# A change to a kernel

A Trainium2 kernel in Tile. Each change is traced through the code before it is run; then its result is given, and at the end why.

## The inputs

From the reference program:

~~~python
D_MODEL = 2048
BATCH = 1
SEQ = 256
DEPTH = 2
GRID_W = 64
CTX_LEN = 256
N_MIXERS = 2
N_LRU = (DEPTH + 1) // 2
N_ATT = DEPTH // 2
LRU_WIDTH = D_MODEL
LRU_BLOCKS = 16
LRU_BLOCK = LRU_WIDTH // LRU_BLOCKS
LRU_C = 8.0
CONV_W = 4
CONV_PAD = (2, 1)
ATT_HEAD_DIM = 64
ATT_HEADS = D_MODEL // (2 * ATT_HEAD_DIM)
ATT_V_DIM = 2 * ATT_HEAD_DIM
ATT_WIDTH = ATT_HEADS * ATT_V_DIM
ROPE_FREQS = ATT_HEAD_DIM // 4
ROPE_BASE = 10000.0
Q_BLOCK = 128
EPS = 1e-6
D_MIX = D_MODEL
SGU_WIDTH = D_MIX // 2
SGU_GROUPS = 8
SGU_GROUP_DIM = SGU_WIDTH // SGU_GROUPS
CHUNK = 128
ATTN_WIDTH = D_MIX - SGU_WIDTH
HEAD_DIM = 128
N_Q_HEADS = ATTN_WIDTH // HEAD_DIM
N_KV_HEADS = 2
KV_WIDTH = N_KV_HEADS * HEAD_DIM
ROPE_THETA = 10000.0
SPLIT_POINTS = (
    SGU_WIDTH,
    2 * SGU_WIDTH,
    3 * SGU_WIDTH,
    3 * SGU_WIDTH + ATTN_WIDTH,
    3 * SGU_WIDTH + ATTN_WIDTH + KV_WIDTH,
    3 * SGU_WIDTH + ATTN_WIDTH + 2 * KV_WIDTH,
)
KV_START = SPLIT_POINTS[3]
def setup_inputs(seed=0):
    out = dict(first_inputs(seed))
    for name, value in second_inputs(seed + 1).items():
        if name != "x":
            out[name + "_2"] = value
    return out
def setup_inputs(seed=0):
    import zlib
    import numpy as np
    out = dict(_drawn_inputs(seed))
    spreads = {}
    factors = {'lru_conv_b': 2.991,
     'lru_gate_b': 8.0,
     'att_q_norm': 8.0,
     'att_k_norm': 8.0,
     'att_lambda': 8.0,
     'att_subln': 5.278,
     'ctx_2': 6.038,
     'norm_w_2': 8.0,
     'b_mod_2': 7.638,
     'b_sgu_2': 8.0,
     'v_norm_w_2': 8.0,
     'q_norm_w_2': 8.0,
     'k_norm_w_2': 8.0}
    for name, (base, spread) in spreads.items():
        noise = np.random.default_rng([zlib.crc32(name.encode()), seed]).standard_normal(out[name].shape)
        drawn = base * np.exp(spread * noise) if base else spread * noise
        out[name] = __import__('jax').numpy.asarray(drawn.astype(out[name].dtype))
    for name, factor in factors.items():
        out[name] = (out[name] * factor).astype(out[name].dtype)
    return out
~~~

## The kernel

This version passes the check below. Parts that the changes do not touch are left out, as marked.

~~~python
import math
from contextlib import ExitStack
import numpy as np
import concourse.bass as bass
import concourse.tile as tile
from concourse import mybir
from concourse._compat import with_exitstack
F32 = mybir.dt.float32
F32R = mybir.dt.float32r
AF = mybir.ActivationFunctionType
ALU = mybir.AluOpType
AX = mybir.AxisListType
PSUM = bass.MemoryType.PSUM
DRAM = bass.MemoryType.DRAM
P = 128
D = 2048
KT = D // P
T = 512
CTX = slice(0, 256)
LAT = slice(256, 512)
EPS = 1e-6
GELU_C = math.sqrt(2.0 / math.pi)
M1 = [(1, 2), (2, 1), (2, 0)], 76
M2 = [(2, 2), (3, 1)], 46
M3 = [(3, 2)], 36
AHEAD = 3
class Net:
    WB = 4
    RB = 7
    def __init__(self, ctx, tc, a, out):
        self.ctx, self.tc, self.nc, self.a, self.out = ctx, tc, tc.nc, a, out
        pool = lambda name, **k: ctx.enter_context(tc.tile_pool(name=name, **k))
        self.const = pool("const", bufs=1)
        self.act = pool("act", bufs=KT)
        self.wp = pool("wp", bufs=1)
        self.msc = pool("msc", bufs=1)
        self.dram = pool("dram", bufs=1, space=DRAM)
        self.pacc = pool("pacc", bufs=4, space=PSUM)
        self.paux = pool("paux", bufs=3, space=PSUM)
        self.pmod = pool("pmod", bufs=1, space=PSUM)
        self.n = 0
        self.xd = self.dram.tile([4, P, 4, T], F32, tag="xd", name="xd")
        self.modv, self.ab = {}, {}
        self.raw0, self.nraw, self.sqs = None, 0, []
        self.clock, self.bg = 0.0, []
        self.mq, self.rate, self.credit = iter(()), 0.0, 0.0
    def nm(self, s):
        self.n += 1
        return f"{s}_{self.n}"
    def mm(self, out, x, y, start, stop):
        self.nc.tensor.matmul(out, x, y, start=start, stop=stop)
        n = 1
        for d in y.shape[1:]:
            n *= d
        self.clock += max(n, 64) / 2400.0 * (1 if x.dtype == F32R else 4)
    def tr(self, out, x):
        self.nc.tensor.transpose(out, x, self.ident)
        self.clock += 0.11
    def spawn(self, gen, delay=0.0):
        self.bg.append([self.clock + delay, gen])
    def step(self):
        for e in list(self.bg):
            if e[0] <= self.clock:
                dt = next(e[1], None)
                if dt is None:
                    self.bg.remove(e)
                else:
                    e[0] = self.clock + dt
    def drain(self, until=lambda: False):
        while self.bg and not until():
            self.clock = max(self.clock, min(e[0] for e in self.bg))
            self.step()
    def hp(self, off=2500):
        return self.tc.high_priority(offset=off)
    def aux(self):
        return self.paux.tile([P, 512], F32, tag="aux", name=self.nm("aux"))
    def more_raw(self, pool):
        self.raw0 = lambda: pool.tile([P, 2, 512], F32, tag="raw0", name=self.nm("raw0"), bufs=8)
    def raw(self):
        if self.raw0 is not None:
            self.nraw += 1
            if self.nraw % 15 < 8:
                return self.raw0()
        return self.wp.tile([P, 2, 512], F32, tag="raw", name=self.nm("raw"), bufs=self.RB)
    def consts(self):
        nc, a, c = self.nc, self.a, self.const
        def ld(name, shape, src):
            t = c.tile(shape, F32, name=name)
            nc.scalar.dma_start(out=t, in_=src)
            return t
# ... lines 91 to 98 left out
        rt = self.wp.tile([P, 4, P], F32, tag="whi", name="rows", bufs=self.WB)
# ... lines 100 to 108 left out
        self.ones = c.tile([P, P], F32, name="ones")
        nc.gpsimd.memset(self.ones, 1.0)
        self.epow = c.tile([P, 32], F32, name="epow")
        nc.gpsimd.memset(self.epow, -0.5)
        self.ebase = c.tile([P, 32], F32, name="ebase")
        nc.gpsimd.memset(self.ebase, math.e)
        self.eps = c.tile([P, 1], F32, name="eps")
        nc.gpsimd.memset(self.eps, EPS)
        self.sc = []
        for b in range(2):
            t = c.tile([P, KT, 32], F32, name=f"sc{b}")
# ... lines 120 to 122 left out
        for i in range(4):
            ps = self.aux()
            self.tr(ps[:, :P], rt[:, i])
            vt = c.tile([P, P], F32, name=f"vec{i}")
            nc.vector.tensor_copy(vt, ps[:, :P])
            self.vec.append(vt)
            if i == 0:
                th = c.tile([P, 64], F32, name="thc")
# ... lines 131 to 139 left out
        self.modb = [v1[:, 0:48], v1[:, 48:96], v2[:, 0:48], v2[:, 48:96]]
# ... lines 141 to 145 left out
        for l in range(4):
            self.modv[l] = c.tile([P, 48, 2], F32, name=f"modv{l}")
            self.ab[l] = c.tile([P, KT, 2], F32, name=f"amul{l}")
    def mod_w(self, l):
        return self.a["mod_w"][l] if l < 2 else self.a["w_mod_2"][l - 2]
    def mod_mm(self, ps, sc, rt, start, stop):
        for g in range(4):
            self.nc.tensor.matmul(ps[32 * g:32 * g + 32, :], sc[g], rt[g], start=start, stop=stop)
        self.clock += 0.9
    def mod_chunk(self, l, ch, ps):
        nc = self.nc
        W, sc = self.mod_w(l), self.sc[l // 2]
# ... lines 158 to 161 left out
        ms = self.msc.tile([P, 512], F32, tag="ms", name=self.nm("ms"))
# ... lines 163 to 165 left out
        p2 = self.aux()
        for j in range(4):
            self.mm(p2[:, 2 * j:2 * j + 2], ms[:, j * P:(j + 1) * P], self.sel, True, True)
        mv = self.modv[l][:, 4 * ch:4 * ch + 4, :]
# ... lines 170 to 177 left out
    def mod_part(self, l, part):
        nc = self.nc
        W, sc = self.mod_w(l), self.sc[l // 2]
        ps = self.pmod.tile([P, 512], F32, tag="mod", name=self.nm("mod"))
        for kt in range(KT):
            rt = []
            for h in range(2):
                x = self.raw()
                c0 = part * D + 1024 * h
                nc.sync.dma_start(out=x.rearrange("p g n -> p (g n)"), in_=W[kt * P:(kt + 1) * P, c0:c0 + 1024])
                rt += [x[:, 0], x[:, 1]]
            self.mod_mm(ps, [sc[:, kt, :]] * 4, rt, kt == 0, kt == KT - 1)
            if kt < KT - 1:
                yield
        ms = self.msc.tile([P, 512], F32, tag="ms", name=self.nm("ms"))
        with self.hp():
            nc.scalar.activation(ms, ps, AF.Copy)
        yield
        p2 = self.pmod.tile([P, 512], F32, tag="mod", name=self.nm("mod"))
        for j in range(4):
            self.tr(p2[:, j * P:(j + 1) * P], ms[:, j * P:(j + 1) * P])
        k = 16 * part
        mv = self.modv[l][:, k:k + 16, :]
        with self.hp(90000):
            for c in range(2):
                nc.vector.tensor_tensor(
                    mv[:, :, c].rearrange("p (g j) -> p g j", j=4),
                    p2.rearrange("p (j g r) -> p r g j", g=4, r=32)[:, c],
                    self.modb[l][:, k:k + 16].rearrange("p (g j) -> p g j", j=4), op=ALU.add)
        if part == 1:
            nc.vector.scalar_tensor_tensor(
                self.ab[l], mv, 1.0, self.normg[l].unsqueeze(2).to_broadcast([P, 16, 2]),
                op0=ALU.add, op1=ALU.mult)
        yield
    def mod_dve(self, pool, l, part, conds=(0, 1), half=(0, 1)):
        nc = self.nc
        W, sc = self.mod_w(l), self.sc[l // 2]
        self.more_raw(pool)
        for h in half:
            acc = pool.tile([P, len(conds), 1024], F32, tag="macc", name=self.nm("macc"))
            xs = []
            for kt in range(KT + AHEAD):
                if kt < KT:
                    x = self.raw().rearrange("p g n -> p (g n)")
                    c0 = part * D + 1024 * h
                    nc.sync.dma_start(out=x, in_=W[kt * P:(kt + 1) * P, c0:c0 + 1024])
                    xs.append(x)
                kt -= AHEAD
                if kt < 0:
                    continue
                x = xs.pop(0)
                for i, c in enumerate(conds):
                    if kt == 0:
                        nc.vector.tensor_scalar(acc[:, i], x, sc[:, kt, c:c + 1], None, op0=ALU.mult)
                    else:
                        nc.vector.scalar_tensor_tensor(acc[:, i], x, sc[:, kt, c:c + 1], acc[:, i],
                                                       op0=ALU.mult, op1=ALU.add)
                yield
            ps = self.pmod.tile([P, 512], F32, tag="mod", name=self.nm("mod"))
            for i in range(2 * len(conds)):
                nc.tensor.matmul(ps[32 * i:32 * i + 32, :], self.ones[:, 0:32],
                                 acc[:, i // 2, 512 * (i % 2):512 * (i % 2) + 512], start=True, stop=True)
            self.clock += 0.9
            n = 64 * len(conds)
            ms = self.msc.tile([P, 512], F32, tag="ms", name=self.nm("ms"))
            with self.hp():
                nc.scalar.activation(ms[:n], ps[:n], AF.Copy)
            yield
            p2 = self.pmod.tile([P, 512], F32, tag="mod", name=self.nm("mod"))
            for j in range(4):
                nc.tensor.transpose(p2[:, j * n:(j + 1) * n], ms[:n, j * P:(j + 1) * P], self.ident[:n, :n])
            self.clock += 0.44
            k = 16 * part + 8 * h
            pv = p2[:, :4 * n].rearrange("p (j i g r) -> p r i g j", j=4, g=2, r=32)[:, 0]
            with self.hp(90000):
                for i, c in enumerate(conds):
                    nc.vector.tensor_tensor(
                        self.modv[l][:, k:k + 8, c].rearrange("p (g j) -> p g j", j=4), pv[:, i],
                        self.modb[l][:, k:k + 8].rearrange("p (g j) -> p g j", j=4), op=ALU.add)
            yield
    def mod_queue(self, parts, ticks):
        def gen():
            for p in parts:
                if isinstance(p, tuple):
                    yield from self.mod_part(*p)
                else:
                    yield from p
        n = sum(18 if isinstance(p, tuple) else 36 for p in parts)
        self.mq, self.rate, self.credit = gen(), n / ticks / 4, 0.0
    def tick(self):
        self.credit += self.rate
        while self.credit >= 1.0 - 1e-9:
            self.credit -= 1.0
            next(self.mq, None)
    def fill(self, n):
        for _ in range(n):
            next(self.mq, None)
    def mod_flush(self):
        for _ in self.mq:
            pass
    def shift(self, l, kt, cond):
        return self.modv[l][:, kt, cond:cond + 1]
    def gate(self, l, kt, cond):
        return self.modv[l][:, 32 + kt, cond:cond + 1]
    def scale(self, l, kt, cond):
        return self.ab[l][:, kt, cond:cond + 1]
    def split(self, dst_hi, dst_lo, src):
        nc = self.nc
        nc.scalar.activation(dst_hi, src, AF.Copy)
        nc.vector.tensor_tensor(dst_lo, src, dst_hi.bitcast(F32), op=ALU.subtract)
    def rows(self, W, kt, c0):
        rt = self.raw()
        self.nc.sync.dma_start(
            out=rt, in_=W[kt * P:(kt + 2) * P, c0:c0 + 512].rearrange("(k p) n -> p k n", p=P))
        return [rt[:, 0], rt[:, 1]]
    def weights(self, W, kc, c0):
        rt = self.rows(W, 4 * kc, c0) + self.rows(W, 4 * kc + 2, c0)
        for h in range(4):
            hi = self.wp.tile([P, 512], F32R, tag="whi", name=self.nm("whi"), bufs=self.WB)
            lo = self.wp.tile([P, 512], F32R, tag="wlo", name=self.nm("wlo"), bufs=self.WB)
            with self.hp(100000):
                self.split(hi, lo, rt[h])
            yield hi, lo
    def gemm(self, W, c0, outs, acts, order=(0, 1, 2, 3), pre=None, spare=0):
        ps = [self.aux() if i < spare else self.pacc.tile([P, 512], F32, tag="acc", name=self.nm("acc"))
              for i in range(len(outs))]
        n = 0
        for kc in order:
            if pre is not None:
                pre(kc)
            ws = self.weights(W, kc, c0)
            for i in range(4):
                ah, al = acts(4 * kc + i)
                if pre is None:
                    self.tick()
                wh, wl = next(ws)
                for p, o in zip(ps, outs):
                    if o[0] == "cm":
                        _, j, lo, hi = o
                        s = slice(j * P, (j + 1) * P)
                        trip = [(wh[:, s], ah[:, lo:hi]), (wh[:, s], al[:, lo:hi]), (wl[:, s], ah[:, lo:hi])]
                        dst = p[:, :hi - lo]
                    else:
                        s = slice(o[1] * P, (o[1] + 1) * P)
                        trip = [(ah[:, s], wh), (ah[:, s], wl), (al[:, s], wh)]
                        dst = p
                    for q, (x, y) in enumerate(trip):
                        self.mm(dst, x, y, n == 0 and q == 0, n == 15 and q == 2)
                    self.step()
                n += 1
        return ps
    def new_act(self):
        return (self.act.tile([P, T], F32R, tag="ah", name=self.nm("ah")),
                self.act.tile([P, T], F32R, tag="al", name=self.nm("al")))
    def to_acts(self, zs, s):
        cache = {}
        def get(kt):
            if kt not in cache:
                self.drain(lambda: zs[kt] is not None)
                zh, zl = self.new_act()
                self.split(zh[:, s], zl[:, s], zs[kt])
                cache[kt] = zh, zl
            return cache[kt]
        return get
    def square_in(self, pool, k, x):
        nc = self.nc
        if k == 0:
            self.acc = pool.tile([P, T], F32, tag="sqacc", name=self.nm("sqacc"))
            nc.scalar.activation(self.acc, x, AF.Square)
            return
        s = pool.tile([P, T], F32, tag="sq", name=self.nm("sq"), bufs=4)
        nc.scalar.activation(s, x, AF.Square)
        if k < 12:
            nc.vector.tensor_tensor(self.acc, self.acc, s, op=ALU.add)
        else:
            self.sqs.append(s)
    def rstd_bcast(self, pool, ss):
        with self.hp(200000):
            r = self.rsqrt(pool, ss, 4, 1.0 / D, EPS)
        self.fill(1)
        p2 = self.aux()
        for t in range(4):
            self.mm(p2[:, t * P:(t + 1) * P], r[:, t:t + 1].to_broadcast([P, P]), self.ident, True, True)
        return p2
    def rstd(self, pool):
        ps = self.aux()
        sqs, self.sqs = [self.acc] + self.sqs, []
        for i, s in enumerate(sqs):
            for t in range(4):
                self.mm(ps[:, 4 * i + t:4 * i + t + 1], s[:, t * P:(t + 1) * P], self.ones[:, 0:1], True, True)
            if i % 2 == 0:
                self.fill(1)
        ss = pool.tile([P, 4], F32, name=self.nm("ss"))
        with self.hp(200000):
            self.nc.vector.tensor_reduce(ss, ps[:, 0:20].rearrange("p (i t) -> p t i", t=4), axis=AX.X, op=ALU.add)
        rb = self.rstd_bcast(pool, ss)
        self.fill(2)
        return rb
    def rsqrt(self, pool, src, n, mul, add):
        nc = self.nc
        v = pool.tile([P, n], F32, tag=f"rs{n}", name=self.nm("rs"), bufs=3)
        nc.vector.tensor_scalar(v, src, mul, add, op0=ALU.mult, op1=ALU.add)
        r = pool.tile([P, n], F32, tag=f"rr{n}", name=self.nm("rr"), bufs=3)
        nc.gpsimd.tensor_tensor(r, v, self.epow[:, :n], op=ALU.pow)
        return r
    def modulate(self, pool, l, kt, x, rb):
        nc = self.nc
        ah, al = self.new_act()
        t = pool.tile([P, T], F32, tag="ht", name=self.nm("ht"), bufs=3)
        nc.vector.tensor_tensor(t, x, rb, op=ALU.mult)
        for cond, s in ((1, CTX), (0, LAT)):
            nc.scalar.activation(ah[:, s], t[:, s], AF.Identity,
                                 bias=self.shift(l, kt, cond), scale=self.scale(l, kt, cond))
            nc.vector.tensor_scalar(t[:, s], t[:, s], self.scale(l, kt, cond), self.shift(l, kt, cond),
                                    op0=ALU.mult, op1=ALU.add)
        nc.vector.tensor_tensor(al, t, ah.bitcast(F32), op=ALU.subtract)
        return ah, al
    def x_tile(self, pool):
        return pool.tile([P, 4, T], F32, tag="x", name=self.nm("x"), bufs=4)
# ... lines 397 to 413 left out
    def spill(self, xs, s):
        for g in range(4):
            self.nc.scalar.dma_start(out=self.xd[g, :, :, s], in_=xs[g][:, :, s])
    def unspill(self, x, g, s):
        (self.nc.sync if g > 1 else self.nc.scalar).dma_start(out=x[:, :, s], in_=self.xd[g, :, :, s])
    def next_acts(self, l, xp, xs, spill, mods):
        self.mod_flush()
        self.mod_queue(*mods)
        rb = self.rstd(xp)
        acts = [self.modulate(xp, l, k, xs[k // 4][:, k % 4], rb) for k in range(KT)]
        self.spill(xs, spill)
        self.raw0 = None
        return lambda kt: acts[kt]
    def w_out(self, l, W, ps, acts, xs, order, s, fin):
        nc = self.nc
        for g in range(4):
            if g < 3:
                self.unspill(xs[g + 1], g + 1, s)
            if g:
                ps = self.gemm(W, g * 512, self.cm(s), acts, order, spare=3 if g % 2 and s.start == 0 else 0)
            with self.hp(200000 if g == 3 else 2500):
                for j in (3, 0, 1, 2) if g == 1 and s.start == 0 else range(4):
                    k = 4 * g + j
                    x = xs[g][:, j]
                    for cond, cs in ((1, CTX), (0, LAT)):
                        if cs.start < s.start:
                            continue
                        po = ps[j][:, cs.start - s.start:cs.stop - s.start]
                        nc.vector.scalar_tensor_tensor(x[:, cs], po, self.gate(l, k, cond), x[:, cs],
                                                       op0=ALU.mult, op1=ALU.add)
                    fin(k)
    @staticmethod
    def cm(s):
        return [("cm", j, s.start, s.stop) for j in range(4)]
    def lru_consts(self, pool):
        nc = self.nc
        t = [pool.tile([P, 32], F32, name=f"lc{i}") for i in range(6)]
        e, z, z2, acc, sp, m = t
# ... lines 452 to 461 left out
        nc.vector.scalar_tensor_tensor(acc, acc, 1.0, z, op0=ALU.add, op1=ALU.mult)
        nc.vector.tensor_scalar(m, m, 0.0, None, op0=ALU.max)
        nc.vector.scalar_tensor_tensor(sp, acc, 2.0, m, op0=ALU.mult, op1=ALU.add)
        self.sp_a = pool.tile([P, 32], F32, name="sp_a")
        nc.vector.tensor_scalar(self.sp_a, sp, -4.0, None, op0=ALU.mult)
        self.sp_t = pool.tile([P, 32], F32, name="sp_t")
        nc.vector.tensor_scalar(self.sp_t, sp, 2.0, None, op0=ALU.mult)
        self.hgb = pool.tile([P, 64], F32, name="hgb")
        nc.vector.tensor_scalar(self.hgb, self.gateb, 0.5, None, op0=ALU.mult)
    def layer0(self):
        nc, a, tc = self.nc, self.a, self.tc
        W, Wo = a["lru_w_in"][0], a["lru_w_out"][0]
        ALL = slice(0, T)
        with tc.tile_pool(name="x0", bufs=1, reuse_waits="tile") as xp:
# ... lines 476 to 486 left out
            ss = xp.tile([P, 4, 2], F32, name="ss0")
            for i, rt in enumerate(rts):
                tt, q = divmod(i, 2)
                sq = xp.tile([P, 1024], F32, tag="sq0", name=self.nm("sq"))
# ... lines 491 to 501 left out
            def mods():
                for kc in range(4):
                    ps = self.pmod.tile([P, 512], F32, tag="mod", name=self.nm("mod")), self.aux()
                    yield from self.mod_chunk(0, 4 + kc, ps[0])
                    yield from self.mod_chunk(0, kc, ps[1])
                    for k in range(4 * kc, 4 * kc + 4):
                        acts.append(self.modulate(xp, 0, k, xs[kc][:, k % 4], rb))
                    yield
            bg = mods()
            def pre(kc):
                while len(acts) < 4 * kc + 4:
                    next(bg)
                self.bg = [[0.0, (0.0 for _ in bg)]]
# ... lines 515 to 517 left out
        acts = acts.__getitem__
        with tc.tile_pool(name="l0", bufs=1, reuse_waits="tile") as lp:
            self.lru_consts(lp)
            self.up = []
            for i in range(4):
                u = lp.tile([P, 2, 259], F32, name=f"upad{i}")
                nc.gpsimd.memset(u, 0.0)
                self.up.append(u)
            zs, zdone = [None] * KT, [None] * KT
            self.mod_queue([(0, 2), (1, 1)], 31)
            for g in range(4):
                if g:
                    ps = self.gemm(W, g * 512, self.cm(ALL), acts)
                self.spawn(self.lru_group(lp, g, ps, zs), 0.0)
                self.step()
                ps2 = self.gemm(W, 2048 + g * 512, self.cm(ALL), acts)
                self.drain(lambda: zs[4 * g + 3] is not None)
                for j in range(4):
                    kt = 4 * g + j
                    t = lp.tile([P, T], F32, tag=("tg", "xc")[j // 2], name=self.nm("tg"), bufs=2)
                    self.silu2(t, ps2[j])
                    nc.vector.scalar_tensor_tensor(zs[kt], zs[kt], 0.5, t, op0=ALU.mult, op1=ALU.mult)
                    zdone[kt] = zs[kt]
            self.drain()
            acts = self.to_acts(zdone, ALL)
            ps = self.gemm(Wo, 0, self.cm(ALL), acts)
        with tc.tile_pool(name="x1", bufs=1, reuse_waits="tile") as xp:
            xs = [self.x_tile(xp) for _ in range(4)]
            self.unspill(xs[0], 0, ALL)
            self.mod_flush()
            self.mod_queue([self.mod_dve(xp, 1, 0)], 12)
            self.w_out(0, Wo, ps, acts, xs, (0, 1, 2, 3), ALL,
                       lambda k: self.square_in(xp, k, xs[k // 4][:, k % 4]))
            return self.next_acts(1, xp, xs, LAT, M1)
    def lru_group(self, lp, g, ps, zs):
# ... lines 553 to 555 left out
        gw, xcs, bufs = {}, {}, {}
        def evac(j):
            with self.hp():
                nc.scalar.activation(us[j][:, :, 2:258], ps[j].rearrange("p (s t) -> p s t", s=2), AF.Copy)
        def conv(j):
            kt = 4 * g + j
            u = us[j]
            xc = lp.tile([P, T], F32, tag="xc", name=self.nm("xc"), bufs=2)
            xc2 = xc.rearrange("p (s t) -> p s t", s=2)
            with self.hp():
# ... lines 566 to 570 left out
                xh = lp.tile([P, T], F32R, tag="xch", name=self.nm("xch"), bufs=2)
                xl = lp.tile([P, T], F32R, tag="xcl", name=self.nm("xcl"), bufs=1)
# ... lines 573 to 575 left out
        def begin(jp):
            rt = self.raw().rearrange("p a (b n e) -> p (a b) n e", b=2, e=P)
            for dg in range(4):
                n = 4 * g + 2 * jp
                nc.sync.dma_start(out=rt[:, dg], in_=gsrc[:, dg, n:n + 2, :])
            for jj in range(2):
                gh = lp.tile([P, 4, P], F32R, tag="gh", name=self.nm("gh"), bufs=2)
                gl = lp.tile([P, 4, P], F32R, tag="gl", name=self.nm("gl"), bufs=2)
                self.split(gh, gl, rt[:, :, jj])
                gw[2 * jp + jj] = gh, gl
            bufs[jp] = [[lp.tile([P, 2, T], F32, tag=f"{s}{d}", name=self.nm(s)) for d in range(2)]
                        for s in ("at", "th", "bx")]
        def gates(j, d):
# ... lines 589 to 594 left out
            for gi in range(2):
# ... lines 596 to 601 left out
                t = lp.tile([P, T], F32, tag="tg", name=self.nm("tg"), bufs=2)
# ... lines 603 to 609 left out
        def scans(jp):
# ... lines 611 to 615 left out
            for jj in range(2):
                kt = 4 * g + 2 * jp + jj
                z = lp.tile([P, T], F32, tag="z", name=self.nm("z"), bufs=KT)
                nc.vector.tensor_tensor_scan(z, at[0][:, jj], bx[0][:, jj], 0.0, op0=ALU.mult, op1=ALU.add)
                hb = bx[0][:, jj]
                A, B = at[1][:, jj], bx[1][:, jj]
# ... lines 622 to 644 left out
    def bcast(self, pool, name, src):
        t = pool.tile([P, src.shape[0]], F32, name=name)
        self.nc.scalar.dma_start(out=t, in_=src.partition_broadcast(P))
        return t
    def rope_consts(self, pool, name, g, nf, mul):
        nc = self.nc
        n = 4 * nf
        c = pool.tile([P, 2, n], F32, name=self.nm("rc"))
        s = pool.tile([P, 2, n], F32, name=self.nm("rs"))
        nc.scalar.dma_start(out=c, in_=self.a[name + "c"].rearrange("(t p) n -> p t n", p=P))
        nc.scalar.dma_start(out=s, in_=self.a[name + "s"].rearrange("(t p) n -> p t n", p=P))
        if mul != 1.0:
            nc.vector.tensor_scalar(g, g, mul, None, op0=ALU.mult)
        gv = g.rearrange("p (a h f) -> p a h f", a=2, h=2)
        for t in range(2):
            nc.vector.tensor_tensor(c[:, t], c[:, t], g, op=ALU.mult)
            sv = s[:, t].rearrange("p (a h f) -> p a h f", a=2, h=2)
            for h in range(2):
                nc.vector.tensor_tensor(sv[:, :, h], sv[:, :, h], gv[:, :, 1 - h], op=ALU.mult)
        return c, s, g
    def tmp(self, pool, tag, bufs):
        return pool.tile([P, 512], F32, tag=tag, name=self.nm(tag), bufs=bufs)
    def normrope(self, pool, ps, n, gd, rc, t, out, late=0):
# ... lines 668 to 672 left out
        with self.hp(-late):
# ... lines 674 to 676 left out
            ss = pool.tile([P, ng], F32, tag=f"ss{ng}", name=self.nm("ss"), bufs=4)
# ... lines 678 to 692 left out
    def transposed(self, srcs, hi, lo):
        nc = self.nc
        ps = self.aux()
        for i, x in enumerate(srcs):
            self.tr(ps[:, i * P:(i + 1) * P], x)
        pv = ps[:, :len(srcs) * P]
        if len(hi.shape) == 3:
            pv = pv.rearrange("p (k n) -> p k n", n=P)
        with self.hp(0):
            nc.scalar.activation(hi, pv, AF.Copy)
            nc.vector.tensor_tensor(lo, pv, hi.bitcast(F32), op=ALU.subtract)
    def silu2(self, dst, ps):
        with self.hp():
            self.nc.scalar.activation(dst, ps, AF.Tanh, scale=0.5)
            self.nc.vector.scalar_tensor_tensor(dst, dst, 1.0, ps, op0=ALU.add, op1=ALU.mult)
    def layer1(self, acts):
        nc, a, tc = self.nc, self.a, self.tc
        W, Wo = a["att_w_in"][0], a["att_w_out"][0]
        lam_init = 0.8 - 0.6 * math.exp(-0.3)
        with tc.tile_pool(name="l1", bufs=1, reuse_waits="tile") as lp:
            qc = self.rope_consts(lp, "rope1", self.bcast(lp, "qg", a["att_q_norm"][0]), 16, 64 ** -0.5)
            kc = self.rope_consts(lp, "rope1", self.bcast(lp, "kg", a["att_k_norm"][0]), 16, 1.0)
            self.sub = sub = lp.tile([P, 1], F32, name="sub")
# ... lines 716 to 718 left out
            lm = lp.tile([P, 2, 64], F32, name="lm")
            nc.vector.tensor_tensor(lm, lv[:, :, 0], lv[:, :, 1], op=ALU.mult)
            ls = lp.tile([P, 2], F32, name="ls")
            nc.vector.tensor_reduce(ls, lm, axis=AX.X, op=ALU.add)
            le = lp.tile([P, 2], F32, name="le")
            nc.gpsimd.tensor_tensor(le, self.ebase[:, :2], ls, op=ALU.pow)
            self.nlam = nlam = lp.tile([P, 1], F32, name="nlam")
# ... lines 726 to 730 left out
            WIN, WS = W, (2.0, 1.6, 1.6, 1.6)
            def kvq(g, W):
# ... lines 733 to 736 left out
                for t, p in enumerate(ps):
                    x = lp.tile([P, 512], F32, tag="kr", name=self.nm("kr"), bufs=4)
# ... lines 739 to 742 left out
                for p in ps:
                    vh = lp.tile([P, 512], F32R, tag="vh", name=self.nm("vh"), bufs=4)
                    vl = lp.tile([P, 512], F32R, tag="vl", name=self.nm("vl"), bufs=4)
# ... lines 746 to 748 left out
                for t, p in enumerate(self.gemm(WIN, c0, tm[2:], acts)):
                    x = lp.tile([P, 512], F32, tag="qr", name=self.nm("qr"), bufs=2)
# ... lines 751 to 753 left out
            def gate(g):
                sg = []
                for p in self.gemm(W, 6144 + 512 * g, self.cm(LAT), acts):
                    x = lp.tile([P, 256], F32, tag="sg", name=self.nm("sg"), bufs=4)
                    self.silu2(x, p[:, :256])
                    sg.append(x)
                def fin():
                    for j in range(4):
                        kt = 4 * g + j
                        while zs[kt] is None:
                            yield 1.0
                        nc.vector.tensor_tensor(zs[kt], zs[kt], sg[j], op=ALU.mult)
                        zdone[kt] = zs[kt]
# ... lines 767 to 779 left out
        with tc.tile_pool(name="x2", bufs=1, reuse_waits="tile") as xp:
# ... lines 781 to 783 left out
            def ctx2():
                for tt in range(2):
                    yield from self.load_tokens(a["ctx_2"][0], tt, tt * P, xs)
            self.spawn(ctx2(), 1.0)
            def fin(k):
                if k == 4:
                    self.drain()
                    for i in range(4):
                        self.square_in(xp, i, xs[0][:, i])
                if k >= 4:
                    self.square_in(xp, k, xs[k // 4][:, k % 4])
            self.w_out(1, Wo, ps, acts, xs, (0, 1, 2, 3), LAT, fin)
            return self.next_acts(2, xp, xs, slice(0, T), M2)
    def diff_group(self, lp, h0, kr, qr, vs, zs, flags, W):
        nc = self.nc
        kq, at, ex = {}, {}, {}
        o4 = lp.tile([P, 4, 256], F32, tag="o4", name=self.nm("o4"))
        def KQ(j):
            js = slice(j * P, (j + 1) * P)
            kh = lp.tile([P, 512], F32R, tag="kh", name=self.nm("kh"))
            kl = lp.tile([P, 512], F32R, tag="kl", name=self.nm("kl"))
            self.transposed([x[:, js] for x in kr], kh, kl)
            qh = lp.tile([P, 256], F32R, tag="qh", name=self.nm("qh"))
            ql = lp.tile([P, 256], F32R, tag="ql", name=self.nm("ql"))
            self.transposed([x[:, js] for x in qr], qh, ql)
            kq[j] = kh, kl, qh, ql
        def A(j, qt):
# ... lines 811 to 817 left out
            mx = lp.tile([P, 2], F32, tag="mx", name=self.nm("mx"), bufs=3)
            sm = lp.tile([P, 2], F32, tag="sm", name=self.nm("sm"), bufs=3)
# ... lines 820 to 826 left out
            rs = lp.tile([P, 2], F32, tag="rsm", name=self.nm("rsm"), bufs=3)
# ... lines 828 to 832 left out
        def B(j, qt):
            if qt == 0:
                at[j] = (lp.tile([P, 4, 256], F32R, tag="ath", name=self.nm("ath")),
                         lp.tile([P, 4, 256], F32R, tag="atl", name=self.nm("atl")))
            qs = slice(qt * P, (qt + 1) * P)
            ath, atl = at[j]
            e = ex[j, qt]
            self.transposed([e[:, k * P:(k + 1) * P] for k in range(4)], ath[:, :, qs], atl[:, :, qs])
        def C(j):
            js = slice(j * P, (j + 1) * P)
            ath, atl = at[j]
            po = self.aux()[:, :256]
            n = 0
            for k in range(4):
                vh, vl = vs[k]
                for x, y in ((vh, ath), (vh, atl), (vl, ath)):
                    self.mm(po, x[:, js], y[:, k, :], n == 0, n == 11)
                    n += 1
            nc.scalar.activation(o4[:, j], po, AF.Copy)
        def norm():
            ms = self.aux()[:, :256]
            for j in range(4):
                so = lp.tile([P, 256], F32, tag="so", name=self.nm("so"), bufs=2)
# ... lines 856 to 859 left out
            r = lp.tile([P, 256], F32, tag="so", name=self.nm("so"), bufs=2)
# ... lines 861 to 863 left out
            for j in range(4):
                rb = self.aux()[:, :256]
                self.mm(rb, self.ident[:, 32 * j:32 * j + 1].to_broadcast([P, P]), r, True, True)
                z = lp.tile([P, 256], F32, tag="z", name=self.nm("z"), bufs=KT)
# ... lines 868 to 894 left out
    def gelu2(self, pool, ps, n):
        nc = self.nc
        x, t = self.tmp(pool, "gx", 4)[:, :n], self.tmp(pool, "gt", 3)[:, :n]
        with self.hp():
            nc.scalar.activation(x, ps, AF.Copy)
        nc.scalar.activation(t, x, AF.Square)
        nc.vector.tensor_scalar(t, t, 0.044715, 1.0, op0=ALU.mult, op1=ALU.add)
        nc.vector.tensor_tensor(t, t, x, op=ALU.mult)
        nc.scalar.activation(t, t, AF.Tanh, scale=GELU_C)
        nc.vector.scalar_tensor_tensor(t, t, 1.0, x, op0=ALU.add, op1=ALU.mult)
        return t
    def layer2(self, l, acts):
        nc, a, tc = self.nc, self.a, self.tc
        li = l - 2
        full = l == 2
        W, Wo = a["w_in_2"][li], a["w_out_2"][li]
        tl = [0, 1, 2, 3] if full else [2, 3]
        s = slice(0, T) if full else LAT
        N = s.stop - s.start
        cm, tm = self.cm(s), [("tm", t) for t in tl]
        order = (2, 3, 0, 1)
        with tc.tile_pool(name=f"l{l}", bufs=1, reuse_waits="tile") as lp:
            zs = [lp.tile([P, 512], F32, tag="z", name=self.nm("z"), bufs=KT)[:, :N] for _ in range(KT)]
            zdone = [None] * KT
            with tc.tile_pool(name=f"l{l}a", bufs=1, reuse_waits="tile") as ap:
                qc = self.rope_consts(ap, "rope2", self.bcast(ap, self.nm("qg"), a["q_norm_w_2"][li]), 32, 128 ** -0.5)
                kc = self.rope_consts(ap, "rope2", self.bcast(ap, self.nm("kg"), a["k_norm_w_2"][li]), 32, 1.0)
                kr, vs, kts = [], [], []
                for t, p in enumerate(self.gemm(W, 4096, [("tm", t) for t in range(4)], acts)):
                    vh = ap.tile([P, 256], F32R, tag="vh", name=self.nm("vh"), bufs=4)
                    vl = ap.tile([P, 256], F32R, tag="vl", name=self.nm("vl"), bufs=4)
# ... lines 926 to 928 left out
                    x = ap.tile([P, 512], F32, tag="qr", name=self.nm("kr"), bufs=4)[:, :256]
                    self.normrope(ap, p[:, :256], 256, 128, kc, t, x)
                    kr.append(x)
                def ktr():
                    for h in range(2):
                        kh = ap.tile([P, 512], F32R, tag="kh", name=self.nm("kh"), bufs=2)
                        kl = ap.tile([P, 512], F32R, tag="kl", name=self.nm("kl"), bufs=2)
                        self.transposed([x[:, h * P:(h + 1) * P] for x in kr], kh, kl)
                        kts.append((kh, kl))
                        yield 2.0
                self.spawn(ktr(), 12.0)
                for h in range(2):
# ... lines 941 to 943 left out
                    for t, p in zip(tl, self.gemm(W, 3072 + 512 * h, tm, acts)):
                        x = ap.tile([P, 512], F32, tag="qr", name=self.nm("qr"), bufs=4)
# ... lines 946 to 953 left out
            with tc.tile_pool(name=f"l{l}s", bufs=1, reuse_waits="tile") as sp:
                wh = sp.tile([P, 1024], F32R, name=self.nm("wsh"))
                wl = sp.tile([P, 1024], F32R, name=self.nm("wsl"))
                bb = self.bcast(sp, self.nm("bsgu"), a["b_sgu_2"][li].rearrange("g p -> (g p)"))
                def wtr():
                    wr = self.raw().rearrange("p k n -> p (k n)")
                    nc.sync.dma_start(out=wr.rearrange("p (g q) -> p g q", g=8),
                                      in_=a["w_sgu_2"][li].rearrange("g p q -> p g q"))
                    yield 4.0
                    for i in range(2):
                        self.transposed([wr[:, (4 * i + j) * P:(4 * i + j + 1) * P] for j in range(4)],
                                        wh[:, 512 * i:512 * i + 512], wl[:, 512 * i:512 * i + 512])
                        yield 2.0
                self.spawn(wtr())
                for h in range(2):
# ... lines 969 to 972 left out
                    for p in self.gemm(W, 1024 + 512 * h, tm, acts):
# ... lines 974 to 977 left out
                        ss = sp.tile([P, 4], F32, tag="vss", name=self.nm("vss"), bufs=3)
# ... lines 979 to 982 left out
                        vh = sp.tile([P, 512], F32R, tag="vh", name=self.nm("vh"), bufs=4)
                        vl = sp.tile([P, 512], F32R, tag="vl", name=self.nm("vl"), bufs=4)
                        self.split(vh, vl, y)
                        vs.append((vh, vl))
                    done = []
                    self.spawn(self.sgu_group(sp, li, h, vs, wh, wl, bb, zs, N, done), 20.0 if full else 12.0)
                    ps = self.gemm(W, 512 * h, cm, acts)
                    self.drain(lambda: len(done) == 4)
                    for j, p in enumerate(ps):
                        g = 4 * h + j
                        y = self.gelu2(sp, p[:, :N], N)
                        nc.vector.scalar_tensor_tensor(zs[g], zs[g], 0.25, y, op0=ALU.mult, op1=ALU.mult)
                        zdone[g] = zs[g]
                self.drain()
                acts = self.to_acts(zdone, s)
                ps = self.gemm(Wo, 0, cm, acts, order)
        with tc.tile_pool(name=f"x{l + 1}", bufs=1, reuse_waits="tile") as xp:
            xs = [self.x_tile(xp) for _ in range(4)]
            self.unspill(xs[0], 0, s)
            if full:
                self.mod_flush()
                self.mod_queue([self.mod_dve(xp, 3, 0)], 12)
                self.w_out(l, Wo, ps, acts, xs, order, s,
                           lambda k: self.square_in(xp, k, xs[k // 4][:, k % 4]))
                return self.next_acts(l + 1, xp, xs, LAT, M3)
            self.w_out(l, Wo, ps, acts, xs, order, s, lambda k: self.store(xp, xs, k))
            self.drain()
    def sgu_group(self, sp, li, h, vs, wh, wl, bb, zs, N, done):
        nc = self.nc
        for j in range(4):
            g = 4 * h + j
            js = slice(j * P, (j + 1) * P)
            gs = slice(g * P, (g + 1) * P)
            ps = self.aux()[:, :N]
            for i, (vh, vl) in enumerate(vs):
                for n, (x, y) in enumerate(((vh, wh), (vh, wl), (vl, wh))):
                    self.mm(ps[:, i * P:(i + 1) * P], x[:, js], y[:, gs], n == 0, n == 2)
            st = self.tmp(sp, "st", 2)[:, :N]
            c3 = lambda x: x.rearrange("p (c q) -> p c q", q=P)
            nc.vector.scalar_tensor_tensor(c3(st), c3(ps), self.vnw[li][:, g:g + 1],
                                           bb[:, gs].unsqueeze(1).to_broadcast([P, N // P, P]),
                                           op0=ALU.mult, op1=ALU.add)
            nc.vector.tensor_tensor(zs[g], zs[g], st, op=ALU.mult)
            done.append(g)
            yield 2.0
    def gqa_group(self, ap, tl, kt, qr, vs, h, zs, zdone):
        nc = self.nc
        W = 1.2
        N = P * len(tl)
# ... lines 1032 to 1034 left out
        qt, at, ex, po = {}, {}, {}, {}
        def Q(j):
            js = slice(j * P, (j + 1) * P)
            qh = ap.tile([P, 512], F32R, tag="qh", name=self.nm("qh"), bufs=1)[:, :N]
            ql = ap.tile([P, 512], F32R, tag="ql", name=self.nm("ql"), bufs=1)[:, :N]
            self.transposed([x[:, js] for x in qr], qh, ql)
            qt[j] = qh, ql
        def A(u):
# ... lines 1043 to 1049 left out
            mx = ap.tile([P, 1], F32, tag="mx", name=self.nm("mx"), bufs=4)
            sm = ap.tile([P, 1], F32, tag="sm", name=self.nm("sm"), bufs=4)
# ... lines 1052 to 1058 left out
        def B(u):
            j, i = units[u]
            nk = 4 if tl[i] >= 2 else 2
            if i % 2 == 0:
                at[j, i // 2] = tuple(ap.tile([P, 4, 256], F32R, tag=t, name=self.nm(t), bufs=1)[:, :nk]
                                      for t in ("ath", "atl"))
            ath, atl = at[j, i // 2]
            qs = slice((i % 2) * P, (i % 2) * P + P)
            e = ex[u]
            self.transposed([e[:, k * P:(k + 1) * P] for k in range(nk)], ath[:, :, qs], atl[:, :, qs])
# ... lines 1069 to 1101 left out
    def store(self, xp, xs, k):
        if k % 4 == 3:
            self.spawn(self.store_group(xp, xs[k // 4], k - 3), 2.0 if k < 15 else 0.0)
    def store_group(self, xp, x, k):
        nc = self.nc
        for t in range(2):
            ps = self.aux()
            for j in range(4):
                self.tr(ps[:, j * P:(j + 1) * P], x[:, j, 256 + t * P:256 + (t + 1) * P])
            o = xp.tile([P, 512], F32, tag="o", name=self.nm("o"), bufs=3)
            nc.scalar.activation(o, ps, AF.Copy)
            nc.scalar.dma_start(out=self.out[0, t * P:(t + 1) * P, k * P:(k + 4) * P], in_=o)
            yield 0.0
@with_exitstack
def net_kernel(ctx: ExitStack, tc: tile.TileContext, a, out, stop=9):
    net = Net(ctx, tc, a, out)
    with tc.manual_schedule(engines={mybir.EngineType.PE, mybir.EngineType.SP}):
        h = net.layer0()
        for l, f in ((1, net.layer1), (2, lambda h: net.layer2(2, h)), (3, lambda h: net.layer2(3, h))):
            if l <= stop:
                h = f(h)
# ... lines 1123 to 1140 left out
_INS = ["x", "c", "ctx", "c_ctx", "mod_w", "mod_b", "norm_g", "lru_w_in", "lru_conv_w", "lru_conv_b", "lru_gate_w",
# ... lines 1142 to 1144 left out
_OUTS = [((1, 256, 2048), "float32")]
def kernel(**inputs):
# ... lines 1147 to 1150 left out
    for name, v in list((n, inputs[n]) for n in _INS) + list(_tables().items()):
        v = np.ascontiguousarray(v)
        arrays[f"in_{name}_dram"] = v
        a[name] = nc.dram_tensor(f"in_{name}_dram", v.shape, mybir.dt.from_np(v.dtype), kind="ExternalInput").ap()
    outs = [nc.dram_tensor(f"out_{i}_dram", shape, mybir.dt.from_np(np.dtype(dt)), kind="ExternalOutput").ap()
# ... lines 1156 to 1161 left out
~~~

## The check

Each version is built for the chip and then run in the instruction-level simulator with its race detector on. The run must end, and the outputs must be finite and agree with the reference within bounds. A version can fail by a data race, a semaphore race, a deadlock, NaN or inf, wrong values, a read of memory that it has not written, or a refusal by the build. The simulator fills memory that was never written with NaN and refuses most reads of bytes that still belong to an earlier tile. Tile gives a tile its slot at its first write; tiles of one tag take their slots in the order in which the code first writes them, while other ready work may be reordered; a deadlock over slots is found when the kernel is built.

## Change 1, to the kernel above

~~~diff
--- before.py
+++ after.py
@@ -20,9 +20,6 @@
 LAT = slice(256, 512)
 EPS = 1e-6
 GELU_C = math.sqrt(2.0 / math.pi)
-M1 = [(1, 2), (2, 1), (2, 0)], 76
-M2 = [(2, 2), (3, 1)], 46
-M3 = [(3, 2)], 36
 AHEAD = 3
 class Net:
     WB = 4
@@ -41,7 +38,7 @@
         self.n = 0
         self.xd = self.dram.tile([4, P, 4, T], F32, tag="xd", name="xd")
         self.modv, self.ab = {}, {}
-        self.raw0, self.nraw, self.sqs = None, 0, []
+        self.raw0, self.nraw, self.acc, self.sqs = None, 0, None, []
         self.clock, self.bg = 0.0, []
         self.mq, self.rate, self.credit = iter(()), 0.0, 0.0
     def nm(self, s):
@@ -209,12 +206,42 @@
                 self.ab[l], mv, 1.0, self.normg[l].unsqueeze(2).to_broadcast([P, 16, 2]),
                 op0=ALU.add, op1=ALU.mult)
         yield
+    def mod_half(self, l, part, h):
+        nc = self.nc
+        W, sc = self.mod_w(l), self.sc[l // 2]
+        ps = self.pmod.tile([P, 512], F32, tag="mod", name=self.nm("mod"))
+        for kt in range(0, KT, 2):
+            rt = []
+            for i in range(2):
+                x = self.raw()
+                c0 = part * D + 1024 * h
+                nc.sync.dma_start(out=x.rearrange("p g n -> p (g n)"),
+                                  in_=W[(kt + i) * P:(kt + i + 1) * P, c0:c0 + 1024])
+                rt += [x[:, 0], x[:, 1]]
+            self.mod_mm(ps, [sc[:, kt + i // 2, :] for i in range(4)], rt, kt == 0, kt == KT - 2)
+            yield
+        ms = self.msc.tile([P, 512], F32, tag="ms", name=self.nm("ms"))
+        with self.hp():
+            nc.scalar.activation(ms, ps, AF.Copy)
+        yield
+        p2 = self.pmod.tile([P, 512], F32, tag="mod", name=self.nm("mod"))
+        for j in range(4):
+            self.tr(p2[:, j * P:(j + 1) * P], ms[:, j * P:(j + 1) * P])
+        k = 16 * part + 8 * h
+        pv = p2.rearrange("p (j i g r) -> p r i g j", j=4, g=2, r=32)
+        with self.hp(90000):
+            for c in range(2):
+                mv = self.modv[l][:, k:k + 8, c].rearrange("p (g j) -> p g j", j=4)
+                nc.vector.tensor_tensor(
+                    mv, pv[:, c, 0], self.modb[l][:, k:k + 8].rearrange("p (g j) -> p g j", j=4), op=ALU.add)
+                nc.vector.tensor_tensor(mv, mv, pv[:, c, 1], op=ALU.add)
+        yield
     def mod_dve(self, pool, l, part, conds=(0, 1), half=(0, 1)):
+        self.more_raw(pool)
         nc = self.nc
         W, sc = self.mod_w(l), self.sc[l // 2]
-        self.more_raw(pool)
         for h in half:
-            acc = pool.tile([P, len(conds), 1024], F32, tag="macc", name=self.nm("macc"))
+            acc = pool.tile([P, 2, 1024], F32, tag="macc", name=self.nm("macc"))
             xs = []
             for kt in range(KT + AHEAD):
                 if kt < KT:
@@ -255,15 +282,11 @@
                         self.modv[l][:, k:k + 8, c].rearrange("p (g j) -> p g j", j=4), pv[:, i],
                         self.modb[l][:, k:k + 8].rearrange("p (g j) -> p g j", j=4), op=ALU.add)
             yield
-    def mod_queue(self, parts, ticks):
+    def mod_queue(self, parts, ticks, n):
         def gen():
             for p in parts:
-                if isinstance(p, tuple):
-                    yield from self.mod_part(*p)
-                else:
-                    yield from p
-        n = sum(18 if isinstance(p, tuple) else 36 for p in parts)
-        self.mq, self.rate, self.credit = gen(), n / ticks / 4, 0.0
+                yield from p
+        self.mq, self.rate, self.credit = gen(), n / ticks, 0.0
     def tick(self):
         self.credit += self.rate
         while self.credit >= 1.0 - 1e-9:
@@ -308,7 +331,7 @@
             ws = self.weights(W, kc, c0)
             for i in range(4):
                 ah, al = acts(4 * kc + i)
-                if pre is None:
+                if pre is None and i == 0:
                     self.tick()
                 wh, wl = next(ws)
                 for p, o in zip(ps, outs):
@@ -341,7 +364,7 @@
         return get
     def square_in(self, pool, k, x):
         nc = self.nc
-        if k == 0:
+        if self.acc is None:
             self.acc = pool.tile([P, T], F32, tag="sqacc", name=self.nm("sqacc"))
             nc.scalar.activation(self.acc, x, AF.Square)
             return
@@ -361,7 +384,7 @@
         return p2
     def rstd(self, pool):
         ps = self.aux()
-        sqs, self.sqs = [self.acc] + self.sqs, []
+        sqs, self.acc, self.sqs = [self.acc] + self.sqs, None, []
         for i, s in enumerate(sqs):
             for t in range(4):
                 self.mm(ps[:, 4 * i + t:4 * i + t + 1], s[:, t * P:(t + 1) * P], self.ones[:, 0:1], True, True)
@@ -426,13 +449,14 @@
         return lambda kt: acts[kt]
     def w_out(self, l, W, ps, acts, xs, order, s, fin):
         nc = self.nc
+        sp = (0, 2) if s.start == 0 else (2,)
         for g in range(4):
             if g < 3:
                 self.unspill(xs[g + 1], g + 1, s)
             if g:
-                ps = self.gemm(W, g * 512, self.cm(s), acts, order, spare=3 if g % 2 and s.start == 0 else 0)
+                ps = self.gemm(W, g * 512, self.cm(s), acts, order, spare=3 if g == 2 else 0)
             with self.hp(200000 if g == 3 else 2500):
-                for j in (3, 0, 1, 2) if g == 1 and s.start == 0 else range(4):
+                for j in (3, 0, 1, 2) if g in sp else range(4):
                     k = 4 * g + j
                     x = xs[g][:, j]
                     for cond, cs in ((1, CTX), (0, LAT)):
@@ -524,7 +548,7 @@
                 nc.gpsimd.memset(u, 0.0)
                 self.up.append(u)
             zs, zdone = [None] * KT, [None] * KT
-            self.mod_queue([(0, 2), (1, 1)], 31)
+            self.mod_queue([self.mod_part(0, 2), self.mod_part(1, 1), self.mod_half(1, 0, 0)], 31, 46)
             for g in range(4):
                 if g:
                     ps = self.gemm(W, g * 512, self.cm(ALL), acts)
@@ -540,15 +564,15 @@
                     zdone[kt] = zs[kt]
             self.drain()
             acts = self.to_acts(zdone, ALL)
-            ps = self.gemm(Wo, 0, self.cm(ALL), acts)
+            ps = self.gemm(Wo, 0, self.cm(ALL), acts, spare=3)
         with tc.tile_pool(name="x1", bufs=1, reuse_waits="tile") as xp:
             xs = [self.x_tile(xp) for _ in range(4)]
             self.unspill(xs[0], 0, ALL)
             self.mod_flush()
-            self.mod_queue([self.mod_dve(xp, 1, 0)], 12)
+            self.mod_queue([self.mod_dve(xp, 1, 0, half=(1,)), self.mod_dve(xp, 1, 2, (0,))], 12, 54)
             self.w_out(0, Wo, ps, acts, xs, (0, 1, 2, 3), ALL,
                        lambda k: self.square_in(xp, k, xs[k // 4][:, k % 4]))
-            return self.next_acts(1, xp, xs, LAT, M1)
+            return self.next_acts(1, xp, xs, LAT, ([self.mod_part(*p) for p in ((2, 1), (2, 0))], 70, 30))
     def lru_group(self, lp, g, ps, zs):
         nc, a = self.nc, self.a
         gsrc = a["lru_gate_w"][0].rearrange("d g n c e -> c (d g) n e")
@@ -793,7 +817,7 @@
                 if k >= 4:
                     self.square_in(xp, k, xs[k // 4][:, k % 4])
             self.w_out(1, Wo, ps, acts, xs, (0, 1, 2, 3), LAT, fin)
-            return self.next_acts(2, xp, xs, slice(0, T), M2)
+            return self.next_acts(2, xp, xs, slice(0, T), ([self.mod_part(2, 2), self.mod_part(3, 1), self.mod_half(3, 0, 0)], 46, 40))
     def diff_group(self, lp, h0, kr, qr, vs, zs, flags, W):
         nc = self.nc
         kq, at, ex = {}, {}, {}
@@ -914,7 +938,7 @@
         cm, tm = self.cm(s), [("tm", t) for t in tl]
         order = (2, 3, 0, 1)
         with tc.tile_pool(name=f"l{l}", bufs=1, reuse_waits="tile") as lp:
-            zs = [lp.tile([P, 512], F32, tag="z", name=self.nm("z"), bufs=KT)[:, :N] for _ in range(KT)]
+            zs = [lp.tile([P, N], F32, tag="z", name=self.nm("z"), bufs=KT) for _ in range(KT)]
             zdone = [None] * KT
             with tc.tile_pool(name=f"l{l}a", bufs=1, reuse_waits="tile") as ap:
                 qc = self.rope_consts(ap, "rope2", self.bcast(ap, self.nm("qg"), a["q_norm_w_2"][li]), 32, 128 ** -0.5)
@@ -985,7 +1009,7 @@
                         self.split(vh, vl, y)
                         vs.append((vh, vl))
                     done = []
-                    self.spawn(self.sgu_group(sp, li, h, vs, wh, wl, bb, zs, N, done), 20.0 if full else 12.0)
+                    self.spawn(self.sgu_group(sp, li, h, vs, wh, wl, bb, zs, N, done), 26.0 if full else 12.0)
                     ps = self.gemm(W, 512 * h, cm, acts)
                     self.drain(lambda: len(done) == 4)
                     for j, p in enumerate(ps):
@@ -995,16 +1019,16 @@
                         zdone[g] = zs[g]
                 self.drain()
                 acts = self.to_acts(zdone, s)
-                ps = self.gemm(Wo, 0, cm, acts, order)
+                ps = self.gemm(Wo, 0, cm, acts, order, spare=3 if full else 0)
         with tc.tile_pool(name=f"x{l + 1}", bufs=1, reuse_waits="tile") as xp:
             xs = [self.x_tile(xp) for _ in range(4)]
             self.unspill(xs[0], 0, s)
             if full:
                 self.mod_flush()
-                self.mod_queue([self.mod_dve(xp, 3, 0)], 12)
+                self.mod_queue([self.mod_dve(xp, 3, 0, half=(1,)), self.mod_dve(xp, 3, 2, (0,), (1,))], 12, 36)
                 self.w_out(l, Wo, ps, acts, xs, order, s,
                            lambda k: self.square_in(xp, k, xs[k // 4][:, k % 4]))
-                return self.next_acts(l + 1, xp, xs, LAT, M3)
+                return self.next_acts(l + 1, xp, xs, LAT, ([self.mod_half(3, 2, 0)], 4, 4))
             self.w_out(l, Wo, ps, acts, xs, order, s, lambda k: self.store(xp, xs, k))
             self.drain()
     def sgu_group(self, sp, li, h, vs, wh, wl, bb, zs, N, done):
~~~

### Trace

1. Hunks in diff order.
- M1, M2 and M3 are removed; `self.acc` starts as None.
- New `mod_half(l, part, h)`: raw tiles, two `pmod` tiles (tag mod, 1 slot), one `ms`, and writes to `modv[l][:, k:k+8]`.
- `mod_dve`: `more_raw` moves up; `macc` is fixed at [P,2,1024].
- `mod_queue` takes generators and a count; `tick` fires once per kc.
- `square_in` and `rstd`: acc is created when it is None and cleared after use.
- `w_out`: `sp`, spare and evacuation order move to g=0/2; for a LAT slice g=2 also takes `spare=3`.
- Layer 0 queue: (0,2), (1,1), first half of (1,0). `gemm(Wo, 0)` gets spare=3. x1 queue: second half of (1,0), and (1,2) for cond 0.
- Queues handed to layers 1 and 2 change.
- Layer 2/3 `zs` tiles become [P,N]; the sgu delay becomes 26.0; spare=3 is set for the full `gemm(Wo, 0)`; x3 and layer 3 queues change.

2. Does `mod_half` compute the right sums? At kt=0, `rt` is rows 0 columns 0-511, rows 0 columns 512-1023, then the same two for rows 1. The `sc` list uses `kt + i // 2` = 0,0,1,1, so it matches. kt=6 takes rows 6 and 7. kt=14 takes 14 and 15 with stop `kt == KT - 2`. There are 8 trips, and each group stays in its own 32-partition quadrant. After the transposes a column is 128j + 64i + 32g + r, with i the row parity and g the column half. `pv[:, c, 0]` and `pv[:, c, 1]` are [p, g, j], the same form as `mv`. Each add has one PSUM input, and the Trainium skill's PSUM page allows one tensor input from PSUM to VectorE. The sum is complete.

3. Is every modulation value written before it is read?
- Layer 1 shift: k 0-7 by `mod_half(1, 0, 0)`, k 8-15 by `mod_dve(..., half=(1,))`. Both precede `modulate` through the `mod_flush` in `next_acts`.
- Layer 1 gate: only cond 0 is written. `w_out` on LAT skips CTX by `if cs.start < s.start: continue`, so cond 1 is not read there.
- Layer 2: (2,1), (2,0) and (2,2) are flushed before use.
- Layer 3 shift is two halves. Its gate has half 1 from `mod_dve` and half 0 from `mod_half(3, 2, 0)`: 10 steps, 6 of them by the fills in `rstd`, the rest at one per tick. Layer 3 has several gemms of 4 ticks before `w_out`. Written in time.

4. Does `mod_dve` with one cond hold? There are 2 matmuls, onto partitions 0-31 and 32-63, so n=64. `ms[:64]` is transposed with `ident[:64, :64]` into 4 blocks of 64 columns = 256. The rearrange gives i=1, so `pv[:, 0]` exists. Steps per half are 16+2=18, giving 54 and 36 as passed. `macc` keeps its earlier size.

5. Does starting at k=3 break the square sum? In layers 0 and 2, g=0 now runs 3,0,1,2. The first call (k=3) finds `self.acc is None` and writes acc by activation; k=0 then adds. The last trips k=12..15 go to `sqs`, so `rstd` sees 5 tiles and 20 columns, and it sets acc to None. Layer 1 starts with i=0 inside `fin(4)`. This is sound.

6. Do the new spares run PE out of aux slots? `paux` has 3 slots, and PE is in `manual_schedule`, so its instructions stay in recorded order. With spare=3, ps[0..2] take all three slots from their first matmul until evacuation after the last. Any aux tile first written on PE between those points would wait on work behind it.
- `gemm(Wo, 0)` in layers 0 and 2: `self.drain()` empties `bg` just before. Ticks run `mod_part`/`mod_half`, which use `pmod` only. No aux is taken.
- `w_out` g=2 in layers 0 and 2: `fin` is `square_in`, nothing is spawned, and `mod_dve` uses `pmod`. No aux is taken.
- `w_out` g=2 in layer 1: `ctx2` is in the background, but `fin(4)`, reached in g=1, calls `self.drain()`. `bg` is empty by g=2.
- In g=0 of the full slices, ps[3] in pacc is evacuated first, which frees the slot that the fourth acc of g=1 needs.

7. The same question for layer 3, where `fin` is `self.store(xp, xs, k)`. With `s = LAT`, s.start is 256. The old expression `3 if g % 2 and s.start == 0 else 0` gave 0 for every g; the new `3 if g == 2 else 0` gives 3 at g=2.
- g=0: k=3 spawns a store group with delay 2.0, which runs inside the g=1 gemm. That gemm has spare 0, so aux is free.
- g=1: order 0..3; k=7 spawns `store_group(xs[1], 4)` with delay 2.0, just before the g=2 gemm.
- g=2: ps[0], ps[1], ps[2] are aux and ps[3] is acc. N=256, so each matmul adds 256/2400 = 0.107 and each output's three add 0.32. Steps 1 to 3 first-write the three aux tiles; step 4 writes acc. Step 7 puts the clock at about 2.24 past the spawn, so `e[0] <= self.clock` holds there and `store_group` runs. The gemm has 64 such output steps, so 57 remain.
- `store_group` does `ps = self.aux()` and four `self.tr` into it. This is a fourth live aux tile over 3 slots.

8. Could one of the three slots free first? Each is read only by the `scalar_tensor_tensor` evacuation in `w_out`, which needs the accumulator's last matmul (`n == 15 and q == 2`). That matmul is recorded after the store transpose on PE, and PE order is fixed, so it cannot pass. `hp` only moves the vector instruction. The cycle is: transpose waits for an aux slot; the slot waits for evacuation; evacuation waits for a later matmul; that matmul waits behind the transpose. No `drain` stands between the spawn at k=7 and the g=2 gemm.

9. Does the 3,0,1,2 order also store stale rows for g=2? k=11 spawns first, but no `step` runs before k=8,9,10 are recorded. Their updates are recorded before the group's reads. This closes.

10. Remaining places: `zs` at [P,N] is smaller in layer 3 and no use is wider than N. The delay of 26.0 is bounded by `self.drain(lambda: len(done) == 4)`. Left-out lines in layer 1 and `gqa_group` do not bear on step 7.

11. Weighing: modulation, square sum and the spares in layers 0 to 2 hold. The layer 3 store group inside the g=2 spare gemm closes a slot cycle on every schedule, since PE order is manual. The forecast is a deadlock over the aux slots, found when the kernel is built.

Verdict before the run: it deadlocks (chance of passing: 4 in 100).

### Result

The version deadlocked.

~~~text
DeadlockException: Deadlock detected!
Tile whi_5220_24767 (needed by I-24769, InstActivation from kernel.py::309) is waiting for a slot of tag 'whi' of pool 'wp' (bufs=4); all of that tag's slots are held by whi_5206_24683, whi_5212_24715, whi_5214_24731, whi_5218_24751.
Tile aux_5208_24696 (needed by I-24697, InstMatmult from kernel.py::54) is waiting for a slot of tag 'aux' of pool 'paux' (bufs=3); all of that tag's slots are held by aux_5198_24659, aux_5199_24660, aux_5200_24661.
Tile raw_5251_24961 (needed by I-24962, InstDMACopy from kernel.py::313) is waiting for a slot of tag 'raw' of pool 'wp' (bufs=7); all of that tag's slots are held by raw_5216_24747, raw_5217_24749, raw_5226_24815, raw_5227_24817, raw_5236_24883, raw_5237_24885, raw_5250_24959.
If the tiles on a line above must be live at the same time, raise bufs= for their tag or give some of them another tag.
  line 1181, in kernel: with tile.TileContext(nc) as tc:
~~~

## Trying a fix

Steps 7 and 8 found this: `aux_5208_24696` is `store_group`'s transpose target in layer 3, and holders `aux_5198_24659` to `aux_5200_24661` are the g=2 spares. The `whi` and `raw` lines follow it. Layer 3 must take no spares; layers 0 to 2 can keep theirs.

~~~diff
--- before.py
+++ after.py
@@ -450,10 +450,10 @@
     def w_out(self, l, W, ps, acts, xs, order, s, fin):
         nc = self.nc
-        sp = (0, 2) if s.start == 0 else (2,)
+        sp = () if l == 3 else (0, 2) if s.start == 0 else (2,)
         for g in range(4):
             if g < 3:
                 self.unspill(xs[g + 1], g + 1, s)
             if g:
-                ps = self.gemm(W, g * 512, self.cm(s), acts, order, spare=3 if g == 2 else 0)
+                ps = self.gemm(W, g * 512, self.cm(s), acts, order, spare=3 if g in sp else 0)
             with self.hp(200000 if g == 3 else 2500):
                 for j in (3, 0, 1, 2) if g in sp else range(4):
~~~

With `sp` empty for layer 3, all four outputs of each gemm sit in `pacc`, whose 4 slots suffice, and the store groups have `paux` alone, as before the change. Layers 0, 1 and 2 still take three spares at g=2. No tile or byte is added. What remains is a wrong value or a race in the new modulation halves, which this deadlock would have hidden; the recount of steps 2 to 5 makes that unlikely. Chance of passing: 90 in 100.

The patched version passed the check.

The run confirms that an empty `sp` for layer 3 ends the deadlock, and that the modulation halves behind it meet the check; the patched version was not run on a chip. Within the check the patch cures the fault. It gives up the change's three spares and its 3, 0, 1, 2 evacuation order in layer 3. The two edited lines were not tested apart. No other printed place needs mending.

## Why change 1 failed

PE is in `manual_schedule`, so a PE instruction that waits for a slot holds up all PE work recorded after it. When all of that tag's slots need such later work for their release, none of them ever frees. The rule comes from the code's slot counts and PE order.

Before the change, `g % 2 and s.start == 0` gave spare 0 for every LAT slice, so the store groups of layer 3 met no aux accumulators. Layer 1, the other LAT caller, can keep its new spare because `fin(4)` drains the background in g=1.

On a chip. The build stops while the instructions are being ordered, so no program exists and nothing reaches a chip.

The trace in hindsight. The forecast was right. Steps 7 and 8 decided it, and they hold: three aux accumulators, a store transpose as fourth, evacuation behind it in PE order.

Step 3 names the wrong flush for one half: `mod_half(1, 0, 0)` sits in the layer 0 queue, which the `mod_flush` before the x1 `mod_queue` empties; the one in `next_acts` empties the x1 queue. The order it claims still holds.

The patched version keeps `mod_half`, the reordered square sum and the layer 0 to 2 spares, which settles the doubts of steps 2 to 6 for the check. Step 5 leans partly on left-out layer 0 lines for `self.acc` being None, and step 10 on left-out uses of `zs`.

To carry over. When accumulators of a gemm on an in-order PE borrow slots from a shared PSUM tag, count for every caller, each layer and slice, which generators `step` or `tick` can run inside that gemm and whether they take the same tag.
